# A change to a kernel

A Trainium2 kernel in raw Bass. Each change is traced through the code before it is run; then its result is given, and at the end why.

## The inputs

From the reference program:

~~~python
D_MODEL = 2048
BATCH = 1
SEQ = 256
DEPTH = 2
MIX_WIDTH = 2048
CONV_WIDTH = 1024
CONV_KERNEL = 31
MOBA_HEADS = 8
MOBA_HEAD_DIM = 128
MOBA_WIDTH = MOBA_HEADS * MOBA_HEAD_DIM
MOBA_BLOCK = 256
MOBA_TOPK = 3
MOBA_QCHUNK = 32
EVEN_IN = 3 * CONV_WIDTH + 4 * MOBA_WIDTH
DSA_HEADS = 16
DSA_HEAD_DIM = 128
DSA_WIDTH = DSA_HEADS * DSA_HEAD_DIM
Q_LORA = 512
KV_LORA = 256
IDX_HEADS = 16
IDX_DIM = 64
DSA_TOPK_MAX = 256
DSA_QCHUNK = 128
ODD_IN = Q_LORA + KV_LORA + IDX_DIM + IDX_HEADS + DSA_WIDTH
N_EVEN = (DEPTH + 1) // 2
N_ODD = DEPTH // 2
EPS = 1e-6
DEPTH_2 = 1
N_DN_HEADS = 8
DN_HEAD_DIM = 128
DN_WIDTH = N_DN_HEADS * DN_HEAD_DIM
N_FOURIER_GROUPS = 8
FOURIER_GROUP_DIM = 128
FOURIER_WIDTH = N_FOURIER_GROUPS * FOURIER_GROUP_DIM
CONV_WIDTH_2 = 5
CHUNK = 64
D_FF = 4 * D_MODEL
N_BRANCHES = 2
SPLIT_SIZES = (DN_WIDTH, DN_WIDTH, DN_WIDTH, DN_WIDTH, FOURIER_WIDTH, 4 * N_DN_HEADS, N_BRANCHES * D_MODEL)
IN_WIDTH = int(sum(SPLIT_SIZES))
def setup_inputs(seed=0):
    out = dict(first_inputs(seed))
    for name, value in second_inputs(seed + 1).items():
        if name != "x":
            out[name + "_2"] = value
    return out
def setup_inputs(seed=0):
    import zlib
    import numpy as np
    out = dict(_drawn_inputs(seed))
    spreads = {}
    factors = {'even_norm': 7.755,
     'even_b_glu': 8.0,
     'even_b_dw': 6.25,
     'even_conv_ln_g': 8.0,
     'even_conv_ln_b': 8.0,
     'even_b_pw': 7.255,
     'odd_norm': 4.294,
     'odd_q_norm': 5.846,
     'odd_kv_norm': 8.0,
     'odd_ik_ln_g': 5.805,
     'odd_ik_ln_b': 6.809,
     'g_mix_2': 4.341,
     'g_dn_head_2': 22.498,
     'g_mlp_2': 12.021,
     'g_final_2': 8.425}
    for name, (base, spread) in spreads.items():
        noise = np.random.default_rng([zlib.crc32(name.encode()), seed]).standard_normal(out[name].shape)
        drawn = base * np.exp(spread * noise) if base else spread * noise
        out[name] = jnp.asarray(drawn.astype(out[name].dtype))
    for name, factor in factors.items():
        out[name] = (out[name] * factor).astype(out[name].dtype)
    return out
~~~

## The kernel

This version passes the check below. Parts that the changes do not touch are left out, as marked.

~~~python
from contextlib import ExitStack
import numpy as np
import concourse.bass as bass
from concourse import mybir
F32 = mybir.dt.float32
F32R = mybir.dt.float32r
BF16 = mybir.dt.bfloat16
ALU = mybir.AluOpType
ACT = mybir.ActivationFunctionType
AX = mybir.AxisListType
P = 128
T = 256
TT = T // P
D = 2048
DC = D // P
EPS = 1e-6
CW = 1024
TAPS = 31
HE, DH = 8, 128
HO = 16
QL, KVL = 512, 256
IH, ID = 16, 64
TOPK = 64
HN = 8
NT = 5
FG = 8
DFF = 8192
LEVELS = 7
UK, UN = 4, 256
SLOTS = 4
GROUP = 2
ROWS = {}
def _rows():
    at = 0
    for name, n in (("even_norm", 16), ("odd_norm", 16), ("g_mix_2", 16), ("g_mlp_2", 16), ("g_final_2", 16),
                    ("even_b_glu", 16), ("even_b_dw", 8), ("even_conv_ln_g", 8), ("even_conv_ln_b", 8),
                    ("even_b_pw", 8), ("even_w_dw", 248), ("odd_q_norm", 4), ("odd_kv_norm", 2), ("g_dn_head_2", 1),
                    ("conv_w_2", 120), ("ik_g", 1), ("ik_b", 1), ("final_norm", 16)):
        ROWS[name] = at
        at += n
    return at
N_ROWS = _rows()
N_PACKS = -(-N_ROWS // P)
ZB = 56
Z_AVAL, Z_AGT, Z_AGATE, Z_Q, Z_K, Z_V, Z_BGATE = (8 * n for n in range(7))
Z_OGATE, Z_QLAT, Z_CQ, Z_CKV, Z_IQ = 0, 16, 48, 52, 16
Z_DQ, Z_DK, Z_DV, Z_DZ, Z_F, Z_DN, Z_DFT = 0, 8, 16, 24, 32, 40, 40
LINEARS = (("even_w_in", 112), ("even_w_pw", 8), ("even_w_out", 32), ("odd_w_in", 20), ("odd_w_iq", 4), ("odd_gate", 24),
           ("odd_w_qb", 8), ("odd_w_uk", 4), ("odd_w_uv", 4), ("odd_w_out", 32), ("w_in_2", 80),
           ("gates", 64), ("mix", 32), ("w_o_2", 32), ("mlp", 256))
UNIT0 = {}
_at = 0
for _name, _n in LINEARS:
    UNIT0[_name] = _at
    _at += _n
UNITS = _at
GROUPS = (("even_w_in", 28), ("even_w_pw", 4), ("even_w_out", 8), ("odd_w_in", 5), ("odd_w_iq", 4), ("odd_gate", 6),
          ("odd_w_qb", 8), ("odd_w_uk", 16), ("odd_w_uv", 8), ("odd_w_out", 8), ("w_in_2", 20),
          ("gates", 16), ("mix", 16), ("w_o_2", 8), ("mlp", 160))
GROUP0 = {}
_at = 0
for _name, _n in GROUPS:
    GROUP0[_name] = _at
    _at += _n
class Steps:
    def __init__(self, sem, names, first=0):
        self.sem = sem
        self.first = first
        self.names = list(names)
        self.n = len(self.names)
        self.index = {name: i for i, name in enumerate(self.names)}
        assert len(self.index) == self.n
    def at(self, name, r=0):
        return r * self.n + (self.index[name] + 1 + self.first)
    def done(self, r):
        return r * self.n + self.first
def four1(v):
    return v.rearrange("p (n i) -> p n i", n=4)
def flat(v):
    return v.rearrange("p d c h -> p (d c h)")
NORMS = ("even_norm", "odd_norm", "final_norm", "g_mix_2", "g_mlp_2", "g_final_2")
SPLIT_ROUND = (0, 1, None, 2, 3, 4)
XB = (0, 8, 16, 24, 32, 64)
KUS = {"even_w_in": 4, "even_w_pw": 2, "even_w_out": 4, "odd_w_in": 4, "odd_gate": 4, "odd_w_iq": 1, "odd_w_qb": 1,
       "odd_w_out": 4, "w_in_2": 4, "w_o_2": 4, "mlp": 4}
A_FREE = (0, UNIT0["even_w_out"], None, UNIT0["odd_w_out"], UNIT0["mlp"])
def build(nc, t, out):
    ctx = ExitStack()
    with ctx:
        def sb(name, shape, dt=F32):
            return ctx.enter_context(nc.sbuf_tensor(name, shape, dt))
        def sem(name):
            return ctx.enter_context(nc.semaphore(name))
        opened = []
        def steps(name, names):
            return Steps(sem(name), names)
        def rounds(name, names):
            opened.append(Steps(sem(name), names, first=1))
            return opened[-1]
        raw = sb("raw", [P, SLOTS, UK * UN])
        w_hi = sb("w_hi", [P, SLOTS, UK * UN], F32R)
# ... lines 102 to 106 left out
        scr = sb("scr", [P, 4, 512])
# ... lines 108 to 112 left out
        one = sb("one", [P, 1])
# ... lines 114 to 125 left out
        lin_ps = ctx.enter_context(nc.psum_tensor("lin_ps", [P, 4, 512], F32))
        ps = ctx.enter_context(nc.psum_tensor("ps", [P, 4, 512], F32))
        raw_in = [sem(f"raw_in{s}") for s in range(SLOTS)]
        hi_done = sem("hi_done")
        lo_done = sem("lo_done")
        unit_used = sem("unit_used")
        part_done = sem("part_done")
        group_free = sem("group_free")
# ... lines 134 to 167 left out
        qb_dve = steps("qb_dve", ["hi", "lo"])
        da_act = [steps(f"da_act{w}", ["stage", "p0", "p1", "ohi"]) for w in range(2)]
        da_pe = [rounds(f"da_pe{w}", ["s", "pt", "o"]) for w in range(2)]
        da_dve = [rounds(f"da_dve{w}", ["mask", "max", "neg", "rsum", "n0", "n1", "ptc", "olo"]) for w in range(2)]
        uv_dve = steps("uv_dve", ["gate", "hi", "lo"])
        sc_pe = steps("sc_pe", ["scal", "cum"])
        sc_act = steps("sc_act", ["b0", "b1", "e", "ln", "ea", "eg", "er"])
        sc_dve = steps("sc_dve", ["a0", "a1", "neg", "abs", "pos", "sp", "nea", "g0", "g1", "gc", "rem", "ne"])
        fo_act = steps("fo_act", ["stage", "ab", "hi"])
        fo_pe = rounds("fo_pe", ["ab", "o"])
        fo_dve = rounds("fo_dve", ["lo"])
        dn_dve = [rounds(f"dn_dve{w}", [f"cv{y}{k}" for k in range(NT) for y in range(3)]
                         + ["rn", "qn", "kn", "gb", "dsub", "dmin", "mt1", "mt2", "qk", "t0", "u0", "mm0"]
                         + [y for l in range(LEVELS - 1) for y in (f"mm{l + 1}", f"t{l + 1}", f"u{l + 1}")]
                         + [f"u{LEVELS}", "vn1a", "vn1b", "vka", "vkb", "r2a", "r2b", "vn2a", "vn2b", "o", "orn",
                            "on0", "on1", "ot", "hi", "lo"]) for w in range(2)]
        dn_act = [rounds(f"dn_act{w}", ["sl0", "sl1", "sl2", "sq", "root", "tok", "dexp"] + [f"x{l}" for l in range(LEVELS)]
                         + ["s", "qs0", "qs1", "os0", "os1", "oroot", "sz"]) for w in range(2)]
        dn_pe = [steps(f"dn_pe{w}", ["l2", "tok", "gc", "gram"] + [y for l in range(LEVELS) for y in (f"x{l}", f"tu{l}")]
                       + ["y1", "s", "ks", "qs", "y2", "o", "ot"]) for w in range(2)]
        mx_act = steps("mx_act", ["siga", "sigb", "sigc", "sigd"])
        mx_dve = steps("mx_dve", ["dng", "frg", "sum", "hi", "lo"])
        ml_dve = rounds("ml_dve", ["sq", "hi", "lo"])
        gate_half = sem("gate_half")
        sw_in = sem("sw_in")
        fin_pe = sem("fin_pe")
        fin_dve = sem("fin_dve")
        e_q, e_v, e_vt = ([z[:, 8 * w + n, :] for w in range(2)] for n in range(3))
        e_s, e_pt = ([z[:, 8 * w + n:8 * w + n + 2, :] for w in range(2)] for n in (3, 5))
        o_q = [scr[:, w, :] for w in range(2)]
        o_s, o_pt = ([z[:, 4 * w + n:4 * w + n + 2, :] for w in range(2)] for n in (48, 50))
        score = z[:, 24:26, :]
        work = z[:, 26:28, :]
        relu = z[:, 28:32, :]
        iq_st = z[:, 32, :]
        small = z[:, 36:41, :]
        small_w = small.rearrange("p a b -> p (a b)")
        addm = dmask[:].rearrange("p a b -> p (a b)").rearrange("p (q k) -> p q k", q=TT)
        ikn = z[:, 33, :]
        def four(v):
            return v.rearrange("p a (c i) -> p (a c) i", c=2)
        class Way:
            def __init__(self, w, two):
# ... lines 211 to 226 left out
        BETA, GG, GC, EG, REM, ER, NEG, AA = range(8)
# ... lines 228 to 230 left out
        def pack(name, src, c0=0, w=P):
            r, done, rows = ROWS[name], 0, src.shape[0]
            while done < rows:
                k, at = divmod(r + done, P)
                n = min(rows - done, P - at)
                consts.append((pk[at:at + n, k * P + c0:k * P + c0 + w], src[done:done + n, :]))
                done += n
# ... lines 238 to 245 left out
        N_CONST = len(consts)
        block = ctx.enter_context(nc.Block())
        def units(v3):
            return v3.rearrange("p (k n) -> p k n", k=UK)
        @block.sync
        def _(sp):
            def load(u, slot, src):
                if not (isinstance(u, int) and u < SLOTS):
                    sp.wait_ge(lo_done, u - SLOTS + 1)
                sp.dma_start(units(raw[:, slot]), src).then_inc(raw_in[slot], 16)
            def stream(name, u0, groups, kus, col0=0, row0=0, per=2):
                v = t[name].rearrange("(k p) n -> p k n", p=P)
                def turn(g0, base):
                    col = g0 * UN if isinstance(g0, int) else sp.snap(g0 * UN)
                    for g in range(per):
                        for q in range(kus):
                            j = g * kus + q
                            k0 = row0 + q * UK
                            load(base + j, (u0 + j) % SLOTS,
                                 v[:, k0:k0 + UK, bass.ds(col + (col0 + g * UN), UN)])
# ... lines 266 to 273 left out
            for w in range(2):
                sp.wait_ge(at_dve[w].sem, at_dve[w].at("lo", HE // 2 - 1))
            sp.dma_start(small_w.rearrange("p (k n) -> p k n", k=DC), small_cols).then_inc(sw_in, 16)
            stream("odd_w_in", UNIT0["odd_w_in"], 3, 4, per=3)
# ... lines 278 to 286 left out
            for n in range(4):
                u = UNIT0["odd_w_uv"] + n
                sp.wait_ge(lo_done, u - SLOTS + 1)
                sp.dma_start(raw[:, n].rearrange("p (h d) -> p h d", h=8), uv[:, 8 * n:8 * n + 8, :]).then_inc(raw_in[n], 16)
            stream("odd_w_out", UNIT0["odd_w_out"], 8, 4)
            for w in range(2):
# ... lines 293 to 324 left out
            def lo(u, slot, first=False):
                pool.wait_ge(hi_done, u + 1)
                if not first:
                    pool.wait_ge(unit_used, u - SLOTS + 1)
                nc.gpsimd.tensor_tensor(w_lo[:, slot], raw[:, slot], w_hi[:, slot].bitcast(F32),
                                        ALU.subtract).then_inc(lo_done, 1)
# ... lines 331 to 339 left out
        def _(act):
# ... lines 341 to 350 left out
            def hi(u, slot, first=False):
                act.wait_ge(raw_in[slot], 16 * (u // SLOTS + 1))
                if not first:
                    act.wait_ge(unit_used, u - SLOTS + 1)
                nc.scalar.activation(w_hi[:, slot], raw[:, slot], ACT.Copy).then_inc(hi_done, 1)
            def his(u0, n):
                s0 = u0 % SLOTS
                assert n % SLOTS == 0
                with act.Fori(0, n // SLOTS) as i:
                    for s in range(SLOTS):
                        slot = (s0 + s) % SLOTS
                        act.wait_ge(raw_in[slot], i * 16 + 16 * ((u0 + s) // SLOTS + 1))
                        act.wait_ge(unit_used, i * SLOTS + (u0 + s - SLOTS + 1))
                        nc.scalar.activation(w_hi[:, slot], raw[:, slot], ACT.Copy).then_inc(hi_done, 1)
            def ahead(u0):
                for s in range(SLOTS):
                    hi(u0 + s, (u0 + s) % SLOTS, first=u0 == 0)
            def norm_squares(r, u0=None):
                for s in range(8):
                    if u0 and s == 6:
                        for n in range(3):
                            hi(u0 + n, (u0 + n) % SLOTS)
                    act.wait_ge(x_done, XB[r] + s + 1)
                    if s >= 2:
                        act.wait_ge(nr_pe.sem, nr_pe.at(f"sum{s - 2}", r))
                    nc.scalar.activation(scr[:, s % 2].rearrange("p (k n) -> p k n", k=2), x[:, 2 * s:2 * s + 2, :],
                                         ACT.Square).then_inc(nr_act.sem, 1)
                if u0:
                    hi(u0 + 3, (u0 + 3) % SLOTS)
                act.wait_ge(nr_pe.sem, nr_pe.at("sum7", r))
                act.wait_ge(bld, 3)
                nc.scalar.activation(scr[:, 0, 0:T], ps[:, 0, 0:T], ACT.Sqrt, bias=eps[:, 0:1],
                                     scale=1.0 / D).then_inc(nr_act.sem, 1)
            def norm_hi(r):
                for s in range(8):
                    act.wait_ge(nr_n.sem, nr_n.at(f"{s}", SPLIT_ROUND[r]))
                    if s == 0 and r:
                        act.wait_ge(unit_used, A_FREE[r])
                    nc.scalar.activation(a[:, 2 * s:2 * s + 2, 0, :],
                                         scr[:, 2 + s % 2].rearrange("p (k n) -> p k n", k=2),
                                         ACT.Copy).then_inc(nr_hi.sem, 1)
# ... lines 392 to 503 left out
            for half in range(2):
                with act.Fori(0, 4) as i:
# ... lines 506 to 517 left out
                    for w in range(2):
                        act.wait_ge(da_pe[w].sem, da_pe[w].at("o", r))
                        if half == 1:
                            act.wait_ge(unit_used, UNIT0["odd_w_uv"] + 2)
                        else:
                            act.wait_ge(unit_used, UNIT0["odd_w_uk"] + 4)
                        nc.scalar.activation(a[:, bass.ds(i * 4 + 2 * w, 2), 0, :], ps[:, 2 * w, :].rearrange("p (k n) -> p k n", k=2),
                                             ACT.Copy).then_inc(da_act[w].sem, 1)
            his(UNIT0["odd_w_out"], 32)
            norm_squares(2, UNIT0["w_in_2"])
# ... lines 528 to 548 left out
            def fourier(g, units):
                act.wait_ge(group_free, GROUP0["w_in_2"] + 4)
                act.wait_ge(table_in, 64)
                act.wait_ge(fo_pe.sem, fo_pe.done(g))
                nc.scalar.copy(z[:, 46, :], z[:, bass.ds(g + Z_F, 1), :].rearrange("p a n -> p (a n)")).then_inc(fo_act.sem, 1)
                act.wait_ge(fo_pe.sem, fo_pe.at("ab", g))
                nc.scalar.activation(z[:, 48:50, :], ps[:, 2, :].rearrange("p (a n) -> p a n", a=2), ACT.Copy).then_inc(fo_act.sem, 1)
                for n in range(max(units, 3)):
                    if n == 2:
                        act.wait_ge(fo_pe.sem, fo_pe.at("o", g))
                        nc.scalar.activation(b[:, bass.ds(g + 8, 1), 0, :].rearrange("p a n -> p (a n)"), ps[:, 3, 0:T],
                                             ACT.Copy).then_inc(fo_act.sem, 1)
                    if n >= units:
                        continue
                    u, slot = UNIT0["w_in_2"] + 22 + n, (n + 2) % SLOTS
                    act.wait_ge(raw_in[slot], g * 32 + 16 * (u // SLOTS + 1))
                    act.wait_ge(unit_used, g * 8 + (u - SLOTS + 1))
                    nc.scalar.activation(w_hi[:, slot], raw[:, slot], ACT.Copy).then_inc(hi_done, 1)
            with act.Fori(0, FG - 1) as g:
                fourier(g, 8)
# ... lines 569 to 572 left out
            with act.Fori(0, HN // 2) as i:
                def fill(n):
                    u, slot = u0 + n + 2, (n + 2) % SLOTS
                    act.wait_ge(raw_in[slot], i * 64 + 16 * (u // SLOTS + 1))
                    act.wait_ge(unit_used, i * 16 + (u - SLOTS + 1))
                    nc.scalar.activation(w_hi[:, slot], raw[:, slot], ACT.Copy).then_inc(hi_done, 1)
                for w in ways:
                    own, dve_sem = dn_act[w.w], dn_dve[w.w]
# ... lines 581 to 593 left out
                for w in ways:
                    own, pe_sem = dn_act[w.w], dn_pe[w.w]
                    act.wait_ge(pe_sem.sem, pe_sem.at("tok", i))
                    nc.scalar.activation(w.tok, four1(w.y_ps), ACT.Copy).then_inc(own.sem, 1)
                fill(4)
                for w in ways:
# ... lines 600 to 603 left out
                for l in range(LEVELS):
                    for w in ways:
                        own, pe_sem = dn_act[w.w], dn_pe[w.w]
                        act.wait_ge(pe_sem.sem, pe_sem.at(f"x{l}", i))
                        nc.scalar.activation(w.x, four1(w.x_ps), ACT.Copy).then_inc(own.sem, 1)
                    fill(6 + l)
                fill(13)
                for w in ways:
                    own, pe_sem = dn_act[w.w], dn_pe[w.w]
                    act.wait_ge(pe_sem.sem, pe_sem.at("s", i))
                    nc.scalar.activation(w.x[:, 0:2, :], four1(w.y_ps)[:, 0:2, :], ACT.Copy).then_inc(own.sem, 1)
                fill(14)
                for w in ways:
# ... lines 617 to 620 left out
                                             scale=dsc[:, EG, d, 1 - d, bass.ds(i * 2 + w.w, 1)]).then_inc(own.sem, 1)
                fill(15)
                for w in ways:
                    own, dve_sem = dn_act[w.w], dn_dve[w.w]
                    act.wait_ge(dve_sem.sem, dve_sem.at("o", i))
                    for c in range(TT):
                        nc.scalar.activation(w.v_dec[:, c, :], w.u[:, c, :], ACT.Square,
                                             accum_out=w.norm[:, c:c + 1]).then_inc(own.sem, 1)
                    act.wait_ge(own.sem, own.at("os1", i))
                    nc.scalar.activation(w.norm[:, 2:4], w.norm[:, 0:2], ACT.Sqrt, bias=eps[:, 0:1],
                                         scale=1.0 / P).then_inc(own.sem, 1)
                for w in ways:
                    nc.scalar.activation(w.x[:, 0:2, :].rearrange("p a n -> p (a n)"),
                                         z[:, bass.ds(i * 2 + (Z_DZ + w.w), 1), :].rearrange("p a n -> p (a n)"),
                                         ACT.Silu).then_inc(dn_act[w.w].sem, 1)
            act.wait_ge(group_free, GROUP0["gates"] + 16)
            for n in range(4):
                gate = z[:, 8 * n:8 * n + 8, :]
                nc.scalar.activation(gate, gate, ACT.Sigmoid).then_inc(mx_act.sem, 1)
            for n in (2, 3):
                hi(UNIT0["mix"] + n, n)
            his(UNIT0["mix"] + 4, 28)
            his(UNIT0["w_o_2"], 32)
            norm_squares(4, UNIT0["mlp"])
            norm_hi(4)
            his(UNIT0["mlp"] + 4, 252)
            norm_squares(5)
        @block.vector
        def _(dve):
            nc.vector.memset(ones[:], 1.0).then_inc(bld, 1)
            nc.vector.memset(eps[:], EPS).then_inc(bld, 1)
            nc.vector.memset(one[:], 1.0).then_inc(bld, 1)
            for s in range(8):
                dve.wait_ge(tp_pe, 1 + s)
                nc.vector.tensor_copy(x[:, 2 * s:2 * s + 2, :],
                                      ps[:, 1 + s % 3, :].rearrange("p (k n) -> p k n", k=2)).then_inc(x_done, 1)
            dve.wait_ge(tp_pe, 9)
            nc.vector.tensor_copy(vec[:, 0:4 * P], ps[:, 0, :]).then_inc(tp_ev, 1)
            nc.vector.tensor_copy(vec[:, 4 * P:N_ROWS], lin_ps[:, 0, 0:N_ROWS - 4 * P]).then_inc(tp_ev, 1)
            def norm(r, last=False):
                g0 = ROWS[NORMS[r]]
                dve.wait_ge(nr_act.sem, nr_act.at("root", r))
                dve.wait_ge(x_done, XB[r] + 8)
                dve.wait_ge(tp_ev, 2)
                nc.vector.reciprocal(rstd[:], scr[:, 0, 0:T]).then_inc(nr_rs.sem, 1)
                dve.wait_ge(nr_rs.sem, nr_rs.at("rstd", r))
                R = SPLIT_ROUND[r]
                for s in range(8):
                    pair = x[:, 2 * s:2 * s + 2, :]
                    t2 = pair if R is None else scr[:, 2 + s % 2].rearrange("p (k n) -> p k n", k=2)
                    if R is not None and s >= 2:
                        dve.wait_ge(nr_lo.sem, nr_lo.at(f"{s - 2}", R))
                    for k in range(2):
                        c = 2 * s + k
                        m = nc.vector.scalar_tensor_tensor(out=t2[:, k, :], in0=x[:, c, :], scalar=vec[:, g0 + c:g0 + c + 1],
                                                           in1=rstd[:], op0=ALU.mult, op1=ALU.mult)
                    if R is None:
                        m.then_inc(x_done, 1)
                        continue
                    m.then_inc(nr_n.sem, 1)
                    if last:
                        dve.wait_ge(nr_n.sem, nr_n.at(f"{s}", R))
                        nc.vector.tensor_copy(z[:, 2 * s:2 * s + 2, :], t2).then_inc(nr_lo.sem, 1)
                    else:
                        dve.wait_ge(nr_hi.sem, nr_hi.at(f"{s}", R))
                        nc.vector.tensor_tensor(a[:, 2 * s:2 * s + 2, 1, :], t2, a[:, 2 * s:2 * s + 2, 0, :].bitcast(F32),
                                                ALU.subtract).then_inc(nr_lo.sem, 1)
            def halves(parity):
                return lin_ps[:, 2 * parity:2 * parity + 2, :].rearrange("p m (s n) -> p m n s", s=2)
            def to_z(name, n, z0, per=2, u=0, g=0):
                kus, u0, g0 = KUS[name], UNIT0[name] + u, GROUP0[name] + g
                def turn(used, zb):
                    for k in range(per):
                        dve.wait_ge(unit_used, used + (k + 1) * kus)
                        nc.vector.tensor_reduce(z[:, bass.ds(zb + 2 * k, 2), :], halves((g0 + k) % 2), AX.X,
                                                ALU.add).then_inc(group_free, 1)
                if n <= per:
                    turn(u0, z0)
                else:
                    with dve.Fori(0, n // per) as i:
                        turn(i * (per * kus) + u0, i * (2 * per) + z0)
            def to_x(name, u=0, g=0):
                u0, g0 = UNIT0[name] + u, GROUP0[name] + g
                with dve.Fori(0, 4) as i:
                    for k in range(2):
                        dve.wait_ge(unit_used, i * 8 + (u0 + 4 * (k + 1)))
                        tmp = scr[:, 2 + k].rearrange("p (m n) -> p m n", m=2)
                        nc.vector.tensor_reduce(tmp, halves((g0 + k) % 2), AX.X, ALU.add).then_inc(group_free, 1)
                        dve.wait_ge(group_free, i * 2 + (g0 + k + 1))
                        xs = x[:, bass.ds(i * 4 + 2 * k, 2), :]
                        nc.vector.tensor_tensor(xs, xs, tmp, ALU.add).then_inc(x_done, 1)
            norm(0)
            to_z("even_w_in", 8, 0)
            def even_out(g):
                dve.wait_ge(unit_used, 4 * g + 4)
                nc.vector.tensor_reduce(z[:, 2 * g:2 * g + 2, :], halves(g % 2), AX.X, ALU.add).then_inc(group_free, 1)
            with dve.Fori(0, 4) as i:
                dve.wait_ge(cv_act.sem, cv_act.at("sig1", i))
# ... lines 719 to 733 left out
                for k in range(2, TAPS):
                    if k in (6, 14, 21, 29):
                        n = (6, 14, 21, 29).index(k)
                        dve.wait_ge(unit_used, i * 16 + (32 + 4 * n + 4))
                        nc.vector.tensor_reduce(z[:, bass.ds(i * 8 + (16 + 2 * n), 2), :], halves(n % 2), AX.X, ALU.add).then_inc(group_free, 1)
                    for c in range(2):
                        dve.wait_ge(cv_dve.sem, cv_dve.at(f"tap{k - 1}{c}", i))
# ... lines 741 to 763 left out
            for s in range(4):
                dve.wait_ge(ln_act.sem, ln_act.at(f"hi{s}"))
                nc.vector.tensor_tensor(b[:, 8 + 2 * s:8 + 2 * s + 2, 1, :], z[:, Z_AGT + 2 * s:Z_AGT + 2 * s + 2, :],
                                        b[:, 8 + 2 * s:8 + 2 * s + 2, 0, :].bitcast(F32), ALU.subtract).then_inc(ln_dve.sem, 1)
            even_out(26)
            even_out(27)
            for g in range(4):
                G = GROUP0["even_w_pw"] + g
# ... lines 772 to 774 left out
                    dve.wait_ge(pw_dve.sem, pw_dve.at("lo", g - 1))
# ... lines 776 to 785 left out
                dve.wait_ge(pw_dve.sem, pw_dve.at("hi", g))
# ... lines 787 to 905 left out
            with dve.Fori(0, 4) as i:
                for k in range(2):
                    g = i * 2 + k
                    G = g + GROUP0["odd_w_qb"]
# ... lines 910 to 914 left out
                    dve.wait_ge(qb_dve.sem, qb_dve.at("hi", g))
# ... lines 916 to 925 left out
            for half in range(2):
# ... lines 927 to 953 left out
                for g4 in range(4):
                    g = 4 * half + g4
                    G = GROUP0["odd_w_uv"] + g
# ... lines 957 to 961 left out
                        dve.wait_ge(uv_dve.sem, uv_dve.at("lo", g - 1))
# ... lines 963 to 969 left out
                    dve.wait_ge(uv_dve.sem, uv_dve.at("hi", g))
# ... lines 971 to 1007 left out
                        dve.wait_ge(fo_act.sem, fo_act.at("hi", g))
# ... lines 1009 to 1013 left out
            with dve.Fori(0, HN // 2) as i:
                h = [i * 2 + w.w for w in ways]
                def per(n, w):
                    return dsc[:, n, :, :, bass.ds(h[w.w], 1)].rearrange("p d c h -> p (d c) h").broadcast_to([P, 4, P])
                def col(n, d, c, w):
                    return dsc[:, n, d, c, bass.ds(h[w.w], 1)]
                def gates_out(n):
                    G = GROUP0["gates"] + n
                    dve.wait_ge(unit_used, i * 16 + (UNIT0["gates"] + 4 * n + 4))
                    place, parts = z[:, bass.ds(i * 2 + 8 * n, 2), :], halves(G % 2)
                    nc.vector.tensor_scalar(place, parts[:, :, :, 0], 0.0, None, ALU.add).then_inc(gate_half, 1)
                    dve.wait_ge(gate_half, i * 4 + (n + 1))
                    nc.vector.tensor_tensor(place, place, parts[:, :, :, 1], ALU.add).then_inc(group_free, 1)
                for w in ways:
                    own = dn_dve[w.w]
                    if w.w == 0:
                        dve.wait_ge(group_free, i * 4 + (GROUP0["w_in_2"] + 20))
                        dve.wait_ge(fo_dve.sem, fo_dve.done(FG))
                    dve.wait_ge(own.sem, own.done(i))
                    dve.wait_ge(dn_act[w.w].sem, dn_act[w.w].done(i))
                    src = [z[:, bass.ds(h[w.w] + 8 * y, 1), :].rearrange("p a n -> p (a n)") for y in range(3)]
                    dst = (w.qk_feat[:, 0, :], w.qk_feat[:, 1, :], w.v_feat)
# ... lines 1036 to 1052 left out
                for w in ways:
                    own = dn_dve[w.w]
                    dve.wait_ge(dn_pe[w.w].sem, dn_pe[w.w].at("gc", i))
                    dve.wait_ge(own.sem, own.at("kn", i))
                    nc.vector.tensor_tensor(w.decay, four1(w.x_ps), per(GC, w), ALU.subtract).then_inc(own.sem, 1)
                    dve.wait_ge(own.sem, own.at("dsub", i))
                    nc.vector.scalar_tensor_tensor(out=w.decay, in0=w.decay, scalar=0.0, in1=dmask[:], op0=ALU.min,
# ... lines 1060 to 1074 left out
                for l in range(LEVELS):
                    if l < LEVELS - 1:
                        for w in ways:
                            dve.wait_ge(dn_pe[w.w].sem, dn_pe[w.w].at(f"x{l}", i))
                            nc.vector.tensor_tensor(dc(w.mm), dc(w.m), lmask[:, l + 1, :, :].unsqueeze(2).broadcast_to([P, 2, 2, P]),
                                                    ALU.mult).then_inc(dn_dve[w.w].sem, 1)
                    if l in (2, 6):
                        gates_out(l // 4 + 1)
                    for w in ways:
# ... lines 1084 to 1086 left out
                        if l < LEVELS - 1:
                            nc.vector.tensor_tensor(w.t, w.t, four1(w.x_ps), ALU.subtract).then_inc(own.sem, 1)
                        nc.vector.tensor_tensor(w.u, w.u, four1(w.y_ps), ALU.subtract).then_inc(own.sem, 1)
                for w in ways:
                    own = dn_dve[w.w]
# ... lines 1092 to 1116 left out
                    nc.vector.reciprocal(w.norm[:, 4:6], w.norm[:, 2:4]).then_inc(own.sem, 1)
                    dve.wait_ge(own.sem, own.at("orn", i))
                    for c in range(TT):
                        nc.vector.tensor_scalar(w.u[:, c, :], w.u[:, c, :], w.norm[:, 4 + c:5 + c], None, ALU.mult).then_inc(own.sem, 1)
                for w in ways:
                    own = dn_dve[w.w]
                    dve.wait_ge(dn_pe[w.w].sem, dn_pe[w.w].at("ot", i))
                    dve.wait_ge(dn_act[w.w].sem, dn_act[w.w].at("sz", i))
                    tmp = w.v_dec[:, 2:4, :].rearrange("p a n -> p (a n)")
                    nc.vector.scalar_tensor_tensor(out=tmp, in0=w.x_ps[:, 0:T], scalar=vec[:, ROWS["g_dn_head_2"]:ROWS["g_dn_head_2"] + 1],
                                                   in1=w.x[:, 0:2, :].rearrange("p a n -> p (a n)"), op0=ALU.mult, op1=ALU.mult).then_inc(own.sem, 1)
                    dve.wait_ge(own.sem, own.at("ot", i))
                    bh = b[:, bass.ds(h[w.w], 1), :, :].rearrange("p a s n -> p (a s) n")
                    nc.vector.tensor_copy(bh[:, 0, :], tmp).then_inc(own.sem, 1)
                    dve.wait_ge(own.sem, own.at("hi", i))
                    nc.vector.tensor_tensor(bh[:, 1, :], tmp, bh[:, 0, :].bitcast(F32), ALU.subtract).then_inc(own.sem, 1)
                gates_out(3)
            own, at = mx_dve.sem, mx_dve.at
            with dve.Fori(0, 4) as i:
                for k in range(2):
                    r = i * 2 + k
                    up, fr = (scr[:, 2 * k + n].rearrange("p (m n) -> p m n", m=2) for n in range(2))
                    for n, (v, y) in enumerate(((up, "dn"), (fr, "fr"))):
                        dve.wait_ge(unit_used, i * 8 + (UNIT0["mix"] + 4 * k + 2 * n + 2))
                        if k == 0 and n == 0:
                            dve.wait_ge(mx_act.sem, mx_act.at("sigd"))
                            dve.wait_ge(dn_dve[1].sem, dn_dve[1].done(HN // 2))
                        nc.vector.tensor_reduce(v, halves((GROUP0["mix"] + n) % 2), AX.X, ALU.add).then_inc(group_free, 1)
                        dve.wait_ge(group_free, i * 4 + (GROUP0["mix"] + 2 * k + n + 1))
                        nc.vector.tensor_tensor(v, v, z[:, bass.ds(i * 2 + (16 * k + 8 * n), 2), :], ALU.mult).then_inc(own, 1)
                    dve.wait_ge(own, at("frg", r))
                    nc.vector.tensor_tensor(fr, up, fr, ALU.add).then_inc(own, 1)
                    dve.wait_ge(own, at("sum", r))
                    aa = a[:, bass.ds(i * 4 + 2 * k, 2), :, :]
                    nc.vector.tensor_copy(aa[:, :, 0, :], fr).then_inc(own, 1)
                    dve.wait_ge(own, at("hi", r))
                    nc.vector.tensor_tensor(aa[:, :, 1, :], fr, aa[:, :, 0, :].bitcast(F32), ALU.subtract).then_inc(own, 1)
            to_x("w_o_2")
            norm(4)
            for ph in range(4):
                g0 = GROUP0["mlp"] + 16 * ph
                with dve.Fori(0, 4) as i:
                    for k in range(2):
                        r = i * 2 + (k + 8 * ph)
                        dve.wait_ge(unit_used, i * 8 + (UNIT0["mlp"] + 64 * ph + 4 * (k + 1)))
                        tmp = scr[:, 2 * k].rearrange("p (m n) -> p m n", m=2)
                        tm2 = scr[:, 2 * k + 1].rearrange("p (m n) -> p m n", m=2)
                        bb = b[:, bass.ds(i * 4 + 2 * k, 2), :, :]
                        if k == 0:
                            dve.wait_ge(ml_dve.sem, ml_dve.done(r))
                        nc.vector.tensor_reduce(tmp, halves((g0 + k) % 2), AX.X, ALU.add).then_inc(group_free, 1)
                        dve.wait_ge(group_free, i * 2 + (g0 + k + 1))
                        nc.vector.scalar_tensor_tensor(out=tm2, in0=tmp, scalar=0.0, in1=tmp, op0=ALU.max, op1=ALU.mult).then_inc(ml_dve.sem, 1)
                        dve.wait_ge(ml_dve.sem, ml_dve.at("sq", r))
                        nc.vector.tensor_copy(bb[:, :, 0, :], tm2).then_inc(ml_dve.sem, 1)
                        dve.wait_ge(ml_dve.sem, ml_dve.at("hi", r))
                        nc.vector.tensor_tensor(bb[:, :, 1, :], tm2, bb[:, :, 0, :].bitcast(F32), ALU.subtract).then_inc(ml_dve.sem, 1)
                to_x("mlp", u=64 * ph + 32, g=16 * ph + 8)
            norm(5, last=True)
# ... lines 1176 to 1179 left out
        def _(pe):
# ... lines 1181 to 1199 left out
            def norm_sums(r):
                for s in range(8):
                    pe.wait_ge(nr_act.sem, nr_act.at(f"sq{s}", r))
                    for k in range(2):
                        m = nc.tensor.matmul(ps[:, 0, 0:T], ones[:], scr[:, s % 2, k * T:(k + 1) * T],
                                             start=(s == 0 and k == 0), stop=(s == 7 and k == 1))
                    m.then_inc(nr_pe.sem, 1)
            def linear(u0, g0, n, kus, src, k0=0, waits=None, per=2):
                slots = lambda j: [(u0 + j * kus + q) % SLOTS for q in range(kus)]
                def turn(u, g, w=None, first=False):
                    for j in range(per):
                        run(u + j * kus, slots(j), g + j, (g0 + j) % 2, src, k0, w if j == 0 else None, not (first and g0 == 0))
                turn(u0, g0, waits, first=True)
                if n > per:
                    with pe.Fori(1, n // per) as i:
                        turn(i * (per * kus) + u0, i * per + g0)
            def product(u, g, parity, q, n, slot, src, k0, wait, free):
# ... lines 1217 to 1221 left out
                for k in range(UK):
# ... lines 1223 to 1225 left out
                    for m in range(2):
# ... lines 1227 to 1229 left out
                        last = nc.tensor.matmul(acc[:, 0:T], lo[:, k, m * P:(m + 1) * P], src[:, kk, 0, :],
                                                start=False, stop=(q == n - 1 and k == UK - 1))
                last.then_inc(unit_used, 1)
            def run(u, slots, g, parity, src, k0, wait, free):
                for q, slot in enumerate(slots):
                    product(u + q, g, parity, q, len(slots), slot, src, k0, wait, free)
            def normed(r):
                def wait(c):
                    if c % 2 == 0:
                        pe.wait_ge(nr_lo.sem, nr_lo.at(f"{c // 2}", SPLIT_ROUND[r]))
                return wait
# ... lines 1241 to 1255 left out
            def ln_ready(c):
                if c % 2 == 0:
                    pe.wait_ge(ln_dve.sem, ln_dve.at(f"lo{c // 2}"))
            linear(UNIT0["even_w_pw"], GROUP0["even_w_pw"], 4, 2, b, k0=8, waits=ln_ready, per=4)
            with pe.Fori(0, HE // 2) as i:
# ... lines 1261 to 1282 left out
            def cat_ready(c):
                if c == 0:
                    pe.wait_ge(pw_dve.sem, pw_dve.at("lo", 3))
                if c >= 8:
                    pe.wait_ge(at_dve[c % 2].sem, at_dve[c % 2].at("lo", (c - 8) // 2))
# ... lines 1288 to 1319 left out
            def cq_ready(c):
                if c == 0:
                    pe.wait_ge(od_dve.sem, od_dve.at("cqlo"))
# ... lines 1323 to 1340 left out
            for n in range(4):
# ... lines 1342 to 1345 left out
                for j in range(4):
                    h = 4 * n + j
                    G = GROUP0["odd_w_uk"] + h
                    pe.wait_ge(group_free, G - 1)
                    pe.wait_ge(qb_dve.sem, qb_dve.at("lo", h // 2))
# ... lines 1351 to 1355 left out
            for half in range(2):
# ... lines 1357 to 1379 left out
                for n in range(2 * half, 2 * half + 2):
# ... lines 1381 to 1386 left out
                    for j in range(2):
                        G = GROUP0["odd_w_uv"] + 2 * n + j
# ... lines 1389 to 1397 left out
            def o_ready(c):
                if c == 0:
                    pe.wait_ge(uv_dve.sem, uv_dve.at("lo", 7))
# ... lines 1401 to 1417 left out
            def fourier(g, groups):
                def unit(n):
                    product(g * 8 + (UNIT0["w_in_2"] + 20 + n), g * 2 + (GROUP0["w_in_2"] + 5 + n // 4),
                            (GROUP0["w_in_2"] + 5 + n // 4) % 2, n % 4, 4, n % 4, a, 0, None, True)
# ... lines 1422 to 1426 left out
                pe.wait_ge(fo_act.sem, fo_act.at("ab", g))
                pe.wait_ge(fo_dve.sem, fo_dve.done(g))
                for q in range(TT):
                    for s in range(2):
# ... lines 1431 to 1439 left out
                def fill(n):
                    g, q = n // 4, n % 4
                    product(i * 16 + (UNIT0["gates"] + n), i * 4 + (GROUP0["gates"] + g), (GROUP0["gates"] + g) % 2,
                            q, 4, q, a, 0, None, True)
                def after(w, engine, name):
                    st = (dn_act if engine == "act" else dn_dve)[w.w]
                    pe.wait_ge(st.sem, st.at(name, i))
# ... lines 1447 to 1511 left out
                for w in ways:
                    after(w, "dve", "vn2b")
                    after(w, "act", "qs1")
                    for c in range(TT):
                        for d in range(2):
                            m = nc.tensor.matmul(blk(w.y_ps, c), w.qk[:, 2 * d + c, :], w.v_new[:, 2 * d + c, :], start=(d == 0), stop=(d == 1))
                    m.then_inc(dn_pe[w.w].sem, 1)
                for w in ways:
                    after(w, "dve", "on1")
                    for c in range(TT):
                        m = nc.tensor.transpose(blk(w.x_ps, c), w.u[:, c, :], ident[:])
                    m.then_inc(dn_pe[w.w].sem, 1)
            u0, g0 = UNIT0["mix"], GROUP0["mix"]
            for w in range(2):
                pe.wait_ge(dn_dve[w].sem, dn_dve[w].done(HN // 2))
            pe.wait_ge(fo_dve.sem, fo_dve.done(FG))
            with pe.Fori(0, 8) as g:
                run(g * 4 + u0, [0, 1], g * 2 + g0, g0 % 2, b, 0, None, True)
                run(g * 4 + (u0 + 2), [2, 3], g * 2 + (g0 + 1), (g0 + 1) % 2, b, 8, None, True)
            def mix_ready(c):
                if c % 2 == 0:
                    pe.wait_ge(mx_dve.sem, mx_dve.at("lo", c // 2))
            linear(UNIT0["w_o_2"], GROUP0["w_o_2"], 8, 4, a, waits=mix_ready)
            norm_sums(4)
            for ph in range(4):
                def hid_ready(c):
                    if c % 2 == 0:
                        pe.wait_ge(ml_dve.sem, ml_dve.at("lo", 8 * ph + c // 2))
                linear(UNIT0["mlp"] + 64 * ph, GROUP0["mlp"] + 16 * ph, 8, 4, a, waits=normed(4) if ph == 0 else None)
                linear(UNIT0["mlp"] + 64 * ph + 32, GROUP0["mlp"] + 16 * ph + 8, 8, 4, b, waits=hid_ready)
            norm_sums(5)
            for s in range(8):
                pe.wait_ge(nr_lo.sem, nr_lo.at(f"{s}", SPLIT_ROUND[5]))
                if s >= 2:
                    pe.wait_ge(fin_dve, s - 1)
                for q in range(TT):
                    for k in range(2):
                        m = nc.tensor.transpose(ps[:, 2 + s % 2, q * T + k * P:q * T + (k + 1) * P], z[:, 2 * s + k, q * P:(q + 1) * P], ident[:])
                m.then_inc(fin_pe, 1)
def _bfloat16(v):
    return (v.astype(np.float32).view(np.uint32) >> 16).astype(np.uint16)
def _tables():
    i = np.arange(P)
# ... lines 1555 to 1577 left out
def kernel(**inputs):
# ... lines 1579 to 1582 left out
    for name, a in {**inputs, **_tables()}.items():
# ... lines 1584 to 1587 left out
        t[name] = nc.dram_tensor(f"in_{name}", a.shape, mybir.dt.from_np(a.dtype), kind="ExternalInput").ap()
    out = nc.dram_tensor("out_x", (T, D), F32, kind="ExternalOutput").ap()
# ... lines 1590 to 1593 left out
~~~

## The check

Each version is built for the chip and then run in the instruction-level simulator with its race detector on. The run must end, and the outputs must be finite and agree with the reference within bounds. A version can fail by a data race, a semaphore race, a deadlock, NaN or inf, wrong values, a read of memory that it has not written, or a refusal by the build. The simulator fills memory that was never written with NaN and refuses most reads of bytes that still belong to an earlier tile.

## Change 1, to the kernel above

~~~diff
--- before.py
+++ after.py
@@ -186,7 +186,8 @@
         dn_pe = [steps(f"dn_pe{w}", ["l2", "tok", "gc", "gram"] + [y for l in range(LEVELS) for y in (f"x{l}", f"tu{l}")]
                        + ["y1", "s", "ks", "qs", "y2", "o", "ot"]) for w in range(2)]
         mx_act = steps("mx_act", ["siga", "sigb", "sigc", "sigd"])
-        mx_dve = steps("mx_dve", ["dng", "frg", "sum", "hi", "lo"])
+        mx_dve = steps("mx_dve", ["dng", "frg", "both", "sum"])
+        mx_hi = steps("mx_hi", ["hi"])
         ml_dve = rounds("ml_dve", ["sq", "hi", "lo"])
         gate_half = sem("gate_half")
         sw_in = sem("sw_in")
@@ -639,8 +640,15 @@
                 nc.scalar.activation(gate, gate, ACT.Sigmoid).then_inc(mx_act.sem, 1)
             for n in (2, 3):
                 hi(UNIT0["mix"] + n, n)
-            his(UNIT0["mix"] + 4, 28)
-            his(UNIT0["w_o_2"], 32)
+            with act.Fori(0, 8) as i:
+                for n in range(4):
+                    u = UNIT0["mix"] + 4 + n
+                    act.wait_ge(raw_in[n], i * 16 + 16 * (u // SLOTS + 1))
+                    act.wait_ge(unit_used, i * SLOTS + (u - SLOTS + 1))
+                    nc.scalar.activation(w_hi[:, n], raw[:, n], ACT.Copy).then_inc(hi_done, 1)
+                act.wait_ge(mx_dve.sem, mx_dve.at("sum", i))
+                nc.scalar.activation(a[:, bass.ds(i * 2, 2), 0, :], lin_ps[:, 2:4, 0:T], ACT.Copy).then_inc(mx_hi.sem, 1)
+            his(UNIT0["w_o_2"] + 4, 28)
             norm_squares(4, UNIT0["mlp"])
             norm_hi(4)
             his(UNIT0["mlp"] + 4, 252)
@@ -1135,22 +1143,28 @@
             with dve.Fori(0, 4) as i:
                 for k in range(2):
                     r = i * 2 + k
-                    up, fr = (scr[:, 2 * k + n].rearrange("p (m n) -> p m n", m=2) for n in range(2))
-                    for n, (v, y) in enumerate(((up, "dn"), (fr, "fr"))):
-                        dve.wait_ge(unit_used, i * 8 + (UNIT0["mix"] + 4 * k + 2 * n + 2))
-                        if k == 0 and n == 0:
-                            dve.wait_ge(mx_act.sem, mx_act.at("sigd"))
-                            dve.wait_ge(dn_dve[1].sem, dn_dve[1].done(HN // 2))
-                        nc.vector.tensor_reduce(v, halves((GROUP0["mix"] + n) % 2), AX.X, ALU.add).then_inc(group_free, 1)
-                        dve.wait_ge(group_free, i * 4 + (GROUP0["mix"] + 2 * k + n + 1))
-                        nc.vector.tensor_tensor(v, v, z[:, bass.ds(i * 2 + (16 * k + 8 * n), 2), :], ALU.mult).then_inc(own, 1)
+                    up = scr[:, k].rearrange("p (m n) -> p m n", m=2)
+                    g_up, g_fr = (z[:, bass.ds(i * 2 + (16 * k + 8 * n), 2), :] for n in range(2))
+                    dve.wait_ge(unit_used, i * 8 + (UNIT0["mix"] + 4 * k + 2))
+                    if k == 0:
+                        dve.wait_ge(mx_act.sem, mx_act.at("sigd"))
+                        dve.wait_ge(dn_dve[1].sem, dn_dve[1].done(HN // 2))
+                    both = [lin_ps[:, 2 * n:2 * n + 2, :].rearrange("p m (s n) -> p m s n", s=2) for n in range(2)]
+                    fr, fr2 = both[1][:, :, 0, :], both[1][:, :, 1, :]
+                    twice = lambda v: v.unsqueeze(2).broadcast_to([P, 2, 2, T])
+                    nc.vector.tensor_tensor(both[0], both[0], twice(g_up), ALU.mult).then_inc(own, 1)
+                    dve.wait_ge(own, at("dng", r))
+                    nc.vector.tensor_reduce(up, halves(0), AX.X, ALU.add).then_inc(group_free, 1)
+                    dve.wait_ge(unit_used, i * 8 + (UNIT0["mix"] + 4 * k + 4))
+                    nc.vector.tensor_tensor(both[1], both[1], twice(g_fr), ALU.mult).then_inc(own, 1)
                     dve.wait_ge(own, at("frg", r))
-                    nc.vector.tensor_tensor(fr, up, fr, ALU.add).then_inc(own, 1)
-                    dve.wait_ge(own, at("sum", r))
+                    dve.wait_ge(group_free, i * 4 + (GROUP0["mix"] + 2 * k + 1))
+                    nc.vector.tensor_tensor(fr, fr, up, ALU.add).then_inc(own, 1)
+                    dve.wait_ge(own, at("both", r))
+                    nc.vector.tensor_tensor(fr, fr, fr2, ALU.add).then_inc(own, 1)
+                    dve.wait_ge(mx_hi.sem, mx_hi.at("hi", r))
                     aa = a[:, bass.ds(i * 4 + 2 * k, 2), :, :]
-                    nc.vector.tensor_copy(aa[:, :, 0, :], fr).then_inc(own, 1)
-                    dve.wait_ge(own, at("hi", r))
-                    nc.vector.tensor_tensor(aa[:, :, 1, :], fr, aa[:, :, 0, :].bitcast(F32), ALU.subtract).then_inc(own, 1)
+                    nc.vector.tensor_tensor(aa[:, :, 1, :], fr, aa[:, :, 0, :].bitcast(F32), ALU.subtract).then_inc(group_free, 1)
             to_x("w_o_2")
             norm(4)
             for ph in range(4):
@@ -1530,7 +1544,7 @@
                 run(g * 4 + (u0 + 2), [2, 3], g * 2 + (g0 + 1), (g0 + 1) % 2, b, 8, None, True)
             def mix_ready(c):
                 if c % 2 == 0:
-                    pe.wait_ge(mx_dve.sem, mx_dve.at("lo", c // 2))
+                    pe.wait_ge(group_free, GROUP0["mix"] + 2 * (c // 2) + 2)
             linear(UNIT0["w_o_2"], GROUP0["w_o_2"], 8, 4, a, waits=mix_ready)
             norm_sums(4)
             for ph in range(4):
~~~

### Trace

1. Hunks in the diff's order.
 - Semaphore hunk: `mx_dve` goes from five names to four (`dng, frg, both, sum`); `mx_hi` is new with one name, `hi`.
 - ACT hunk: `his(mix+4, 28)` and `his(w_o_2, 32)` become an 8-trip loop of four `hi` copies plus one copy from `lin_ps[:, 2:4, 0:T]` to the hi plane of `a`, then `his(w_o_2+4, 28)`.
 - Vector hunk: the mix combine now works in place in `lin_ps`; `up` is `scr[:, k]`; the lo write increments `group_free`; the wait on `mx_hi` is new.
 - PE hunk: `mix_ready` waits on `group_free` in place of `mx_dve` "lo".

2. Unit count on ACT. The loop covers `u = mix+4+n` with offset `i * SLOTS`, so mix+4 to mix+35. Mix has 32 units, so this is mix+4..31 and w_o_2+0..3. `his(UNIT0["w_o_2"] + 4, 28)` covers the rest. 32+28 = 60, equal to the old 28+32. UNIT0["mix"] is the sum 112+8+32+20+4+24+8+4+4+32+80+64 = 392, a multiple of 4, so slot n is right for unit mix+4+n. The replacement converts every unit once and in order.

3. `mx_dve` counts. Round r increments: g_up multiply (4r+1), g_fr multiply (4r+2), `fr + up` (4r+3), `fr + fr2` (4r+4). The waits `at("dng", r)`, `at("frg", r)`, `at("both", r)` and ACT's `at("sum", i)` ask for exactly these. `mx_hi` rises once per ACT trip, and `at("hi", r)` = r+1. These match for r = 0, 3 and 7.

4. `group_free` counts. GROUP0["mix"] is 28+4+8+5+4+6+8+16+8+8+20+16 = 131. Round r adds one at the reduce (131+2r+1) and one at the lo subtract (131+2r+2). The wait `i * 4 + (131 + 2k + 1)` equals 131+2r+1. `mix_ready` for chunk pair s asks 131+2s+2, which the lo subtract of round s supplies. After eight rounds the total is 147 = GROUP0["w_o_2"]. The count holds.

5. Can ACT and PE block each other? Trip i of ACT needs `unit_used` up to mix+4i+4, that is, PE's round i. Those units were converted before trip i. `product`'s own waits are left out, but the visible `pe.wait_ge(group_free, G - 1)` in `odd_w_uk` shows the rule of two groups in flight. By that rule, group 132+2i needs 131+2i, given by the lo subtract of round i-1, and group 133+2i needs 132+2i, given by the reduce of round i. ACT's `sum` wait comes after its four copies, and the DVE reaches `sum` without anything from that ACT trip's end. No cycle appears.

6. Which banks hold which group? PE says `run(g * 4 + u0, [0, 1], g * 2 + g0, g0 % 2, b, 0, None, True)` and then `(g0 + 1) % 2, b, 8`. With g0 = 131 the first group (dn, chunks of `b` from 0, units mix+4g+0 and +1) has parity 1, and the second (fr, units +2 and +3) has parity 0. `halves(parity)` is `lin_ps[:, 2 * parity:2 * parity + 2, :]`. So dn lies in banks 2 and 3 and fr in banks 0 and 1. The body of `product` is left out, yet the removed reads agree: after `unit_used` mix+2 the old code reduced `halves((GROUP0["mix"] + 0) % 2)` = `halves(1)`, and that version gave correct values.

7. What does the new code touch? `both[0]` is `lin_ps[:, 0:2]` and `both[1]` is `lin_ps[:, 2:4]`, with no `GROUP0["mix"]` in the index; the reduce is `halves(0)`. The wait before them is `unit_used >= mix + 4k + 2` (394 in round 0). That wait proves that dn, in banks 2 and 3, is complete. It proves nothing about banks 0 and 1, which units mix+2 and mix+3 are about to fill or are filling.

8. Is there some other line that orders them? In round 0, PE's fr group 132 needs group 130 freed: `gates_out(3)` of the last trip brings `group_free` to 131, before the mix loop. Its operands are units mix+2 and mix+3, converted by ACT after the sigmoids by `hi(UNIT0["mix"] + n, n)`. None of these waits on the DVE's `dng`. The DVE waits only on `unit_used` 394, `mx_act` and `dn_dve`. So the DVE reads and writes banks 0 and 1 while TensorE writes them, with no wait in either direction. The Trainium skill's PSUM page states that two engines on the same bank and quadrant at once raise `PSUM_COLLISION`, without arbitration.

9. The same on the other pair. The reduce of `halves(0)` raises `group_free` to 132, and PE takes that as group 131 freed: it may start group 133 (round 1 dn) in banks 2 and 3. The DVE then multiplies `both[1]` in place in banks 2 and 3, adds into it, and ACT reads `lin_ps[:, 2:4, 0:T]`. These also run against PE's writes of group 133. Every round repeats both conflicts, and the gates would multiply the wrong products as well: g_up meets banks that should hold fr.

10. Operand legality. `nc.vector.tensor_tensor(fr, fr, fr2, ALU.add)` takes both inputs from PSUM. The Trainium skill's PSUM page says a VectorE instruction may take at most one tensor input from PSUM, and that the second is read as zeros with no error reported. So this line drops the second half of the fr sum, or a builder that checks the rule refuses it; the printed lines do not decide which. `gates_out` sidesteps this form by moving one half into SBUF first. The multiplies by `twice(g_up)` have one PSUM input and are legal; the F32 writes to PSUM are 4-byte.

11. Scratch reuse. `up` uses `scr[:, 0]` and `scr[:, 1]`; `to_x` uses 2 and 3. `norm_squares(4)` writes 0 and 1 only after `x_done` from `to_x`, later in the DVE's order with waits. Round r+2 rewrites `up` after the `both` wait has covered its read. Nothing is wrong there.

12. Weighing. The counts are sound, but the hard-coded bank pair ignores that 131 is odd, so from round 0 the DVE edits banks 0 and 1 unordered with TensorE's writes. That holds on every schedule. The two-PSUM add is a second definite fault; it would come first only if the build refuses it, and the stated behaviour is silent zeros. Wrong values would follow in any case. The forecast is a data race on `lin_ps` in the mix section.

Verdict before the run: it fails with a data race (chance of passing: 3 in 100).

### Result

The version was refused by the build.

~~~text
AssertionError: tensor_tensor: in0 and in1 cannot both be in PSUM; an instruction reads at most one non-scalar input from PSUM (copy one to SBUF first)
  line 1604, in kernel: build(nc, t, out)
  line 656, in build: @block.vector
  line 1164, in _: nc.vector.tensor_tensor(fr, fr, fr2, ALU.add).then_inc(own, 1)
~~~

## Trying a fix

Step 10 found it: line 1164, `tensor_tensor(fr, fr, fr2, ALU.add)`, has both in0 and in1 in PSUM. Folding `fr2` into the SBUF tile `up` leaves one PSUM input per add. Steps 6 to 9's swapped banks are mended in the DVE and ACT lines.

~~~diff
--- before.py
+++ after.py
@@ -648,5 +648,6 @@
                     nc.scalar.activation(w_hi[:, n], raw[:, n], ACT.Copy).then_inc(hi_done, 1)
                 act.wait_ge(mx_dve.sem, mx_dve.at("sum", i))
-                nc.scalar.activation(a[:, bass.ds(i * 2, 2), 0, :], lin_ps[:, 2:4, 0:T], ACT.Copy).then_inc(mx_hi.sem, 1)
+                bank = 2 * ((GROUP0["mix"] + 1) % 2)
+                nc.scalar.activation(a[:, bass.ds(i * 2, 2), 0, :], lin_ps[:, bank:bank + 2, 0:T], ACT.Copy).then_inc(mx_hi.sem, 1)
             his(UNIT0["w_o_2"] + 4, 28)
             norm_squares(4, UNIT0["mlp"])
@@ -1150,17 +1151,18 @@
                         dve.wait_ge(mx_act.sem, mx_act.at("sigd"))
                         dve.wait_ge(dn_dve[1].sem, dn_dve[1].done(HN // 2))
-                    both = [lin_ps[:, 2 * n:2 * n + 2, :].rearrange("p m (s n) -> p m s n", s=2) for n in range(2)]
+                    both = [lin_ps[:, 2 * e:2 * e + 2, :].rearrange("p m (s n) -> p m s n", s=2)
+                            for e in (GROUP0["mix"] % 2, (GROUP0["mix"] + 1) % 2)]
                     fr, fr2 = both[1][:, :, 0, :], both[1][:, :, 1, :]
                     twice = lambda v: v.unsqueeze(2).broadcast_to([P, 2, 2, T])
                     nc.vector.tensor_tensor(both[0], both[0], twice(g_up), ALU.mult).then_inc(own, 1)
                     dve.wait_ge(own, at("dng", r))
-                    nc.vector.tensor_reduce(up, halves(0), AX.X, ALU.add).then_inc(group_free, 1)
+                    nc.vector.tensor_reduce(up, halves(GROUP0["mix"] % 2), AX.X, ALU.add).then_inc(group_free, 1)
                     dve.wait_ge(unit_used, i * 8 + (UNIT0["mix"] + 4 * k + 4))
                     nc.vector.tensor_tensor(both[1], both[1], twice(g_fr), ALU.mult).then_inc(own, 1)
                     dve.wait_ge(own, at("frg", r))
                     dve.wait_ge(group_free, i * 4 + (GROUP0["mix"] + 2 * k + 1))
+                    nc.vector.tensor_tensor(up, up, fr2, ALU.add).then_inc(own, 1)
+                    dve.wait_ge(own, at("both", r))
                     nc.vector.tensor_tensor(fr, fr, up, ALU.add).then_inc(own, 1)
-                    dve.wait_ge(own, at("both", r))
-                    nc.vector.tensor_tensor(fr, fr, fr2, ALU.add).then_inc(own, 1)
                     dve.wait_ge(mx_hi.sem, mx_hi.at("hi", r))
                     aa = a[:, bass.ds(i * 4 + 2 * k, 2), :, :]
~~~

Each add now has one PSUM input, and `dng`, `frg`, `both` and `sum` keep their counts. With GROUP0["mix"] odd, dn is edited in banks 2 and 3 and fr in banks 0 and 1, each after its own `unit_used` wait and before its `group_free` release. ACT reads fr between `sum` and `hi`. The remaining risk is the left-out body of `product` and the changed rounding order; a pass is likely. Chance of passing: 85 in 100.

The patched version passed the check.

The pass confirms that the build accepts the adds and that the check finds no race or wrong value with the banks chosen by `GROUP0["mix"]`. The patch cures the fault; no run tested the bank lines alone, and the patched version was not run on a chip. It gives up no part of the change: fr still stays in PSUM, ACT still writes the hi plane, and no wait was added. The printed code shows no other place to mend.

## Why change 1 failed

The limit of one PSUM tensor input per VectorE instruction, on the Trainium skill's PSUM page, is enforced while the instruction is built, so no wait or schedule matters. Before the change, `tensor_reduce` folded the halves into `scr`, and the later add read only SBUF.

The hidden second fault has its own rule: a `unit_used` wait proves groups complete only up to its count, and PE may already be writing the next group into the other two banks, so bank and wait must follow the same parity.

On a chip. The build refuses this version, so no program exists and nothing reaches a chip.

The trace in hindsight. Step 10 found the line and the limit, then left it open: "the printed lines do not decide which". Step 12 ranked it second because "the stated behaviour is silent zeros". That took a statement about an instruction being executed as evidence that the build has no check. The check builds before it simulates, and both operands are visibly views of `lin_ps`, so an operand that a skill page rules out should have come ahead of any fault that needs a run. The printed `gates_out` was a further sign: it moves one half into `z` with `tensor_scalar` before adding the other.

Steps 6 to 9 recount correctly: `GROUP0["mix"]` is 131, so dn falls on parity 1, while the change took `halves(0)` after `unit_used` 394. That bank mistake is real by the code, but the race that the trace forecast was never run, since the build stopped first. The patched version does not have it: `both` is ordered by `GROUP0["mix"] % 2`, the reduce uses `halves(GROUP0["mix"] % 2)`, and ACT reads from `bank`.

To carry over. When a change moves VectorE arithmetic into PSUM, list the memory of both tensor inputs of every new two-input instruction. Rank a pair that lies wholly in PSUM as a build refusal, ahead of any race that needs a run.
